# Reordering the DMA queue, the vector engine's per-step work, the attention score matmuls and the norm-factor broadcast in the two-segment trunk

A Trainium2 kernel in raw Bass, reviewed for correctness before it was run.

## The reference

~~~python
import math
import jax, jax.numpy as jnp
from jax import lax
import numpy as np
D_MODEL = 1024
BATCH = 1
SEQ = 1024
DEPTH = 2
CHUNK = 64
Q_BLOCK = 128
EPS = 1e-6
A_HEADS = D_MODEL // 128
A_HEAD_DIM = 64
A_V_DIM = 2 * A_HEAD_DIM
B_HEAD_DIM = 64
B_Q_HEADS = D_MODEL // B_HEAD_DIM
B_KV_HEADS = 4
B_GROUP = B_Q_HEADS // B_KV_HEADS
WINDOW = 128
WINDOW_CHUNKS = WINDOW // CHUNK
D_FF = 4 * D_MODEL
N_A = (DEPTH + 1) // 2
N_B = DEPTH - N_A
kernel_name = "yoco_diffattn_swa_sink_alibi_trunk"
def rms_norm(x, g):
    xf = x.astype(jnp.float32)
    y = xf * lax.rsqrt(jnp.mean(xf * xf, axis=-1, keepdims=True) + EPS)
    return (y * g.astype(jnp.float32)).astype(x.dtype)
def alibi_slopes(n_heads):
    i = jnp.arange(1, n_heads + 1, dtype=jnp.float32)
    return jnp.exp2(-8.0 * i / n_heads)
def sq_relu_mlp(h, w_up, w_down):
    u = jax.nn.relu(h @ w_up)
    return (u * u) @ w_down
def diff_attention(h, w_qkv, q_g, k_g, lq1, lk1, lq2, lk2, subln_g, w_o, lambda_init):
    b, s, _ = h.shape
    qk_w = A_HEADS * 2 * A_HEAD_DIM
    qkv = h @ w_qkv
    q = qkv[..., :qk_w].reshape(b, s, A_HEADS, 2, A_HEAD_DIM)
    k = qkv[..., qk_w:2 * qk_w].reshape(b, s, A_HEADS, 2, A_HEAD_DIM)
    v = qkv[..., 2 * qk_w:].reshape(b, s, A_HEADS, A_V_DIM)
    q = rms_norm(q, q_g) * (A_HEAD_DIM ** -0.5)
    k = rms_norm(k, k_g)
    f32 = jnp.float32
    lam = (jnp.exp(jnp.sum(lq1.astype(f32) * lk1.astype(f32)))
           - jnp.exp(jnp.sum(lq2.astype(f32) * lk2.astype(f32))) + lambda_init)
    slopes = alibi_slopes(A_HEADS)
    pos = jnp.arange(s)
    nqb = s // Q_BLOCK
    qb = jnp.moveaxis(q.reshape(b, nqb, Q_BLOCK, A_HEADS, 2, A_HEAD_DIM), 1, 0)
    def attend_block(args):
        q_blk, blk = args
        qpos = blk * Q_BLOCK + jnp.arange(Q_BLOCK)
        logits = jnp.einsum('bqhcd,bkhcd->bhcqk', q_blk, k).astype(f32)
        dist = jnp.abs(qpos[:, None] - pos[None, :]).astype(f32)
        allowed = (pos[None, :] // CHUNK) <= (qpos[:, None] // CHUNK)
        logits = logits - slopes[None, :, None, None, None] * dist
        logits = jnp.where(allowed, logits, -jnp.inf)
        p = jax.nn.softmax(logits, axis=-1)
        wts = p[:, :, 0] - lam * p[:, :, 1]
        return jnp.einsum('bhqk,bkhe->bqhe', wts.astype(v.dtype), v)
    o = lax.map(attend_block, (qb, jnp.arange(nqb)))
    o = jnp.moveaxis(o, 0, 1).reshape(b, s, A_HEADS, A_V_DIM)
    o = rms_norm(o, subln_g) * (1.0 - lambda_init)
    return o.reshape(b, s, A_HEADS * A_V_DIM) @ w_o
def shared_kv(h_stream, kv_norm_g, w_kv, k_g):
    b, s, _ = h_stream.shape
    kv = rms_norm(h_stream, kv_norm_g) @ w_kv
    kvw = B_KV_HEADS * B_HEAD_DIM
    k = kv[..., :kvw].reshape(b, s, B_KV_HEADS, B_HEAD_DIM)
    v = kv[..., kvw:].reshape(b, s, B_KV_HEADS, B_HEAD_DIM)
    return rms_norm(k, k_g), v
def swa_sink_attention(h, w_q, q_g, sinks, w_o, k, v):
    b, s, _ = h.shape
    nc = s // CHUNK
    wc = WINDOW_CHUNKS
    f32 = jnp.float32
    q = (h @ w_q).reshape(b, s, B_KV_HEADS, B_GROUP, B_HEAD_DIM)
    q = rms_norm(q, q_g) * (B_HEAD_DIM ** -0.5)
    qc = q.reshape(b, nc, CHUNK, B_KV_HEADS, B_GROUP, B_HEAD_DIM)
    pad = ((0, 0), (wc - 1, 0), (0, 0), (0, 0), (0, 0))
    kpad = jnp.pad(k.reshape(b, nc, CHUNK, B_KV_HEADS, B_HEAD_DIM), pad)
    vpad = jnp.pad(v.reshape(b, nc, CHUNK, B_KV_HEADS, B_HEAD_DIM), pad)
    kb = jnp.concatenate([kpad[:, j:j + nc] for j in range(wc)], axis=2)
    vb = jnp.concatenate([vpad[:, j:j + nc] for j in range(wc)], axis=2)
    c = jnp.arange(nc)
    qpos = c[:, None] * CHUNK + jnp.arange(CHUNK)[None, :]
    kpos = (c[:, None] - wc + 1) * CHUNK + jnp.arange(wc * CHUNK)[None, :]
    valid = kpos >= 0
    dist = jnp.abs(qpos[:, :, None] - kpos[:, None, :]).astype(f32)
    slopes = alibi_slopes(B_Q_HEADS).reshape(B_KV_HEADS, B_GROUP)
    logits = jnp.einsum('bnqhgd,bnkhd->bnhgqk', qc, kb).astype(f32)
    logits = logits - slopes[None, None, :, :, None, None] * dist[None, :, None, None, :, :]
    logits = jnp.where(valid[None, :, None, None, None, :], logits, -jnp.inf)
    sink = jnp.broadcast_to(sinks.astype(f32).reshape(1, 1, B_KV_HEADS, B_GROUP, 1, 1),
                            logits.shape[:-1] + (1,))
    p = jax.nn.softmax(jnp.concatenate([logits, sink], axis=-1), axis=-1)[..., :-1]
    o = jnp.einsum('bnhgqk,bnkhd->bnqhgd', p.astype(vb.dtype), vb)
    return o.reshape(b, s, B_Q_HEADS * B_HEAD_DIM) @ w_o
def setup_inputs(seed: int = 0) -> dict:
    key = jax.random.key(seed)
    ks = jax.random.split(key, 24)
    f32 = jnp.float32
    res_scale = (2.0 * DEPTH) ** -0.5
    def nrm(k, shape, scale):
        return jax.random.normal(k, shape, f32) * scale
    def gain(k, shape):
        return 1.0 + 0.05 * jax.random.normal(k, shape, f32)
    a_qkv_out = 2 * A_HEADS * 2 * A_HEAD_DIM + A_HEADS * A_V_DIM
    return {
        "x": jax.random.normal(ks[0], (BATCH, SEQ, D_MODEL), f32),
        "attn_norm_g": gain(ks[1], (DEPTH, D_MODEL)),
        "mlp_norm_g": gain(ks[2], (DEPTH, D_MODEL)),
        "a_w_qkv": nrm(ks[3], (N_A, D_MODEL, a_qkv_out), D_MODEL ** -0.5),
        "a_q_norm_g": gain(ks[4], (N_A, A_HEAD_DIM)),
        "a_k_norm_g": gain(ks[5], (N_A, A_HEAD_DIM)),
        "a_lambda_q1": nrm(ks[6], (N_A, A_HEAD_DIM), 0.1),
        "a_lambda_k1": nrm(ks[7], (N_A, A_HEAD_DIM), 0.1),
        "a_lambda_q2": nrm(ks[8], (N_A, A_HEAD_DIM), 0.1),
        "a_lambda_k2": nrm(ks[9], (N_A, A_HEAD_DIM), 0.1),
        "a_subln_g": gain(ks[10], (N_A, A_V_DIM)),
        "a_w_o": nrm(ks[11], (N_A, A_HEADS * A_V_DIM, D_MODEL), (A_HEADS * A_V_DIM) ** -0.5 * res_scale),
        "kv_norm_g": gain(ks[12], (D_MODEL,)),
        "w_kv": nrm(ks[13], (D_MODEL, 2 * B_KV_HEADS * B_HEAD_DIM), D_MODEL ** -0.5),
        "kv_k_norm_g": gain(ks[14], (B_HEAD_DIM,)),
        "b_w_q": nrm(ks[15], (N_B, D_MODEL, B_Q_HEADS * B_HEAD_DIM), D_MODEL ** -0.5),
        "b_q_norm_g": gain(ks[16], (N_B, B_HEAD_DIM)),
        "b_sinks": nrm(ks[17], (N_B, B_Q_HEADS), 1.0),
        "b_w_o": nrm(ks[18], (N_B, B_Q_HEADS * B_HEAD_DIM, D_MODEL), (B_Q_HEADS * B_HEAD_DIM) ** -0.5 * res_scale),
        "mlp_w_up": nrm(ks[19], (DEPTH, D_MODEL, D_FF), D_MODEL ** -0.5),
        "mlp_w_down": nrm(ks[20], (DEPTH, D_FF, D_MODEL), D_FF ** -0.5 * res_scale),
    }
def reference(x, attn_norm_g, mlp_norm_g, a_w_qkv, a_q_norm_g, a_k_norm_g, a_lambda_q1,
              a_lambda_k1, a_lambda_q2, a_lambda_k2, a_subln_g, a_w_o, kv_norm_g, w_kv,
              kv_k_norm_g, b_w_q, b_q_norm_g, b_sinks, b_w_o, mlp_w_up, mlp_w_down):
    k_sh = None
    v_sh = None
    for l in range(DEPTH):
        h = rms_norm(x, attn_norm_g[l])
        if l < N_A:
            lambda_init = 0.8 - 0.6 * math.exp(-0.3 * l)
            x = x + diff_attention(h, a_w_qkv[l], a_q_norm_g[l], a_k_norm_g[l],
                                   a_lambda_q1[l], a_lambda_k1[l], a_lambda_q2[l], a_lambda_k2[l],
                                   a_subln_g[l], a_w_o[l], lambda_init)
        else:
            j = l - N_A
            x = x + swa_sink_attention(h, b_w_q[j], b_q_norm_g[j], b_sinks[j], b_w_o[j], k_sh, v_sh)
        x = x + sq_relu_mlp(rms_norm(x, mlp_norm_g[l]), mlp_w_up[l], mlp_w_down[l])
        if l == N_A - 1:
            k_sh, v_sh = shared_kv(x, kv_norm_g, w_kv, kv_k_norm_g)
    return x
_drawn_inputs = setup_inputs
def setup_inputs(seed=0):
    import zlib
    import numpy as np
    out = dict(_drawn_inputs(seed))
    spreads = {}
    factors = {'a_q_norm_g': 3.183,
     'a_k_norm_g': 2.784,
     'a_lambda_q1': 5.37,
     'a_lambda_k2': 8.0,
     'kv_norm_g': 7.11,
     'kv_k_norm_g': 8.0,
     'b_q_norm_g': 8.0,
     'b_sinks': 8.0}
    for name, (base, spread) in spreads.items():
        noise = np.random.default_rng([zlib.crc32(name.encode()), seed]).standard_normal(out[name].shape)
        drawn = base * np.exp(spread * noise) if base else spread * noise
        out[name] = __import__('jax').numpy.asarray(drawn.astype(out[name].dtype))
    for name, factor in factors.items():
        out[name] = (out[name] * factor).astype(out[name].dtype)
    return out
~~~

## The kernel before

This version passed the check below.

Parts that the change does not touch are left out, as marked.

~~~python
from contextlib import ExitStack
import concourse.bass as bass
import numpy as np
from concourse import mybir
ALU = mybir.AluOpType
ACT = mybir.ActivationFunctionType
F32 = mybir.dt.float32
F32R = mybir.dt.float32r
I32 = mybir.dt.int32
AX_X = mybir.AxisListType.X
P = 128
D = 1024
S = 1024
KC = D // P
NB = S // P
HALF = S // 2
NH = D // P
HD = 64
KVH = 4
GRP = D // HD // KVH
CH = 64
FF = 4 * D
EPS = 1e-6
LAM0 = 0.8 - 0.6 * float(np.exp(-0.3 * 0))
NU = FF // (2 * P)
NP = 2 * NU
OPS = 7 * NP
SLICES = 4
SLOTS = ("A11", "S1", "S2", "A12", "S3", "A22", "S4")
UNITS = 4
LEAD = 4
HOME = {"A22": 0, "S4": 1, "S3": 2, "A12": 3, "A11": 4, "S1": 5, "S2": 6}
SPLITS = 7 * UNITS + 14 * SLICES
MASK = -1e30
LOWEST = -3.0e38
EARLY = (7, 3)
O_STEP = 4
CONSTS = 18
# ... lines 39 to 75 left out
def at_place(k):
# ... lines 77 to 81 left out
    return (n + 1, "A11") if j == 4 else (n, ("S1", "S2", "A12", "S3", "", "A22", "S4")[j])
def load_at(k):
    return [(s, h) for s in range(SLICES) for h in range(14)
            if product(NU + 4 * s - 1, SLOTS[h // 2]) + 1 == k]
# ... lines 86 to 88 left out
def trunk(nc, io):
    ctx = ExitStack()
    with ctx:
        def sb(name, shape, dt=F32, scope=ctx):
            return scope.enter_context(nc.sbuf_tensor(name, shape, dt))
        def sem(name):
            return ctx.enter_context(nc.semaphore(name))
# ... lines 96 to 215 left out
        score = [ctx.enter_context(nc.psum_tensor(f"score{i}", [P, 2 * HALF], F32)) for i in range(2)]
        proj = ctx.enter_context(nc.psum_tensor("proj", [P, HALF], F32))
        trb = [ctx.enter_context(nc.psum_tensor(f"trb{i}", [P, HALF], F32)) for i in range(2)]
        pv = ctx.enter_context(nc.psum_tensor("pv", [P, HALF], F32))
        bank = [[score[i][:, HALF * h:HALF * (h + 1)] for h in range(2)] for i in range(2)]
        x_dram = nc.dram_tensor("xT_dram", [P, KC, S], F32, kind="Internal").ap()
        u_dram = nc.dram_tensor("u_dram", [NU, P, 7, HALF], F32, kind="Internal").ap()
# ... lines 223 to 315 left out
        TILE = {(0, 0): 0, (0, 1): 4, (1, 0): 3, (1, 1): 6}
# ... lines 317 to 319 left out
        FINAL = ((0, 0, "P2"), (1, 1, "P5"), (1, 0, "P4"), (0, 1, "P3"))
# ... lines 321 to 347 left out
        def qkv_bank(h, s):
            return pv if isinstance(h, int) and h < 0 and s % 2 == 0 else proj
        def score_cols(j, lo):
            first = HALF * (j % 2) + 256 * (j // 2)
            return score[0][:, first + lo:first + 256]
        def uses_b(g, lag, proj_on, which):
            if isinstance(g, int) and g == 0:
                plan, _ = plan_b(0, 0, list(which), False)
                return plan
# ... lines 357 to 361 left out
        def _(sp):
# ... lines 363 to 367 left out
            small = [(gains[:, i + 1, :], src.rearrange("(c p) -> p c", p=P))
                     for i, src in enumerate((io["mlp_norm_g"][0], io["mlp_norm_g"][1],
                                              io["kv_norm_g"], io["attn_norm_g"][1]))]
            for i, src in enumerate((io["a_q_norm_g"][0], io["a_k_norm_g"][0], io["b_q_norm_g"][0], io["kv_k_norm_g"])):
                for half in range(2):
                    small.append((heads64[HD * half:HD * (half + 1), i:i + 1], src.rearrange("(p a) -> p a", a=1)))
            small.append((gsub[:, :], io["a_subln_g"][0].rearrange("(p a) -> p a", a=1)))
            for i, name in enumerate(("a_lambda_q1", "a_lambda_k1", "a_lambda_q2", "a_lambda_k2")):
                small.append((lam_in[:, i:i + 1], io[name][0].rearrange("(p a) -> p a", a=1)))
            small.append((sink_col[:, :], io["b_sinks"][0].rearrange("(p a) -> p a", a=1)))
# ... lines 378 to 398 left out
            def segment(seg):
                wo = w_out[seg].rearrange("(k p) n -> p k n", p=P)
                up = w_up[seg].rearrange("(kp j p) n -> p j kp n", j=2, p=P)
                def load_wo(i):
                    if i >= 2 or seg:
                        sp.wait_ge(w_lo_done, KC * seg + i - 1)
                    sp.dma_start(w_raw[i % 2], wo[:, :, P * i:P * (i + 1)]).then_inc(w_in[i % 2], 16)
                def load_pair(n):
                    if n < NU:
                        src = up[:, :, :, 256 * n:256 * (n + 1)]
                    else:
                        s, p = divmod(n - NU, 4)
                        src = w_down[seg][D * s:D * (s + 1), 256 * p:256 * (p + 1)].rearrange(
                            "(kp j p) n -> p j kp n", j=2, p=P)
                    for j in range(2):
                        sp.dma_start(w_quad[n % 2][:, j, :, :], src[:, j, :, :]).then_inc(wq_in[n % 2], 16)
                def load_unit(u):
                    for i in range(2):
                        for half in range(2):
                            sp.dma_start(quad[u % 2][:, TILE[i, half], :],
                                         x_dram[:, 2 * u + i, HALF * half:HALF * (half + 1)]).then_inc(quad_in[u % 2], 16)
                if seg == 0:
                    sp.wait_ge(qkv_ready, NH * NB)
                    for i in range(4):
                        sp.wait_ge(x_stored[i], 4 * 16)
                else:
                    sp.wait_ge(pb_ready, 6 * NB)
                load_wo(0)
                load_wo(1)
                sp.wait_ge(o_split, KC * (seg + 1))
                if seg:
                    sp.wait_ge(x_kept, 16 * 4)
                load_unit(0)
                load_pair(0)
                load_unit(1)
                for i in range(KC):
                    if i + 2 < KC:
                        load_wo(i + 2)
                    if i in (3, 5):
                        u = (i + 1) // 2
                        sp.wait_ge(op_split, unit_splits(seg, u - 2, 6))
                        load_unit(u)
                    for half in range(2):
                        sp.wait_ge(xs_ready, 16 * seg + 2 * i + half + 1)
                        sp.dma_start(x_dram[:, i, HALF * half:HALF * (half + 1)], xs[:, half, :])\
                            .then_inc(x_parked[half], 16)
                    if i == KC - 2:
                        sp.wait_ge(w_lo_done, KC * (seg + 1))
                        load_pair(1)
                def load_refill(s, h):
                    slot, v = divmod(h, 2)
                    if h == 0:
                        for i in range(2):
                            sp.wait_ge(u_first[i], 16 * (NU // 2 * seg + 2 * s + 2))
                            sp.wait_ge(u_stored[i], 16 * (NU // 2 * seg + 2 * s + 2))
                    sp.wait_ge(prod, products(seg, NU + 4 * s - 1, SLOTS[slot]))
                    sp.dma_start(refill_place(h, 1).bitcast(F32),
                                 u_dram[UNITS * s + 2 * v:UNITS * s + 2 * v + 2, :, slot, :].rearrange("u p n -> p u n"))\
                        .then_inc(raw_in[h], 16)
                def load_xT(c):
                    sp.dma_start(xT[:, c, :], x_dram[:, c, :]).then_inc(xT_in[c], 16)
                def store_out(m):
                    p, t = divmod(m, 4)
                    i, half, _ = FINAL[t]
                    sp.wait_ge(out_staged, m + 1)
                    sp.dma_start(
                        io["out"][0].rearrange("(h b p) d -> p h b d", h=2, p=P)[:, half, :, P * (2 * p + i):P * (2 * p + i + 1)],
                        ss[:, HALF * (m % 2):HALF * (m % 2 + 1)].rearrange("p (b d) -> p b d", d=P))\
                        .then_inc(out_done[m % 2], 16)
                def store_first(n):
                    sp.wait_ge(u_scaled, NU * seg + n + 1)
                    sp.dma_start(u_dram[n, :, 0, :], quad[n % 2][:, 0, :]).then_inc(u_first[n % 2], 16)
                def store_rest(n):
                    sp.wait_ge(u_summed, 4 * NU * seg + 4 * (n + 1))
                    sp.dma_start(u_dram[n, :, 1:7, :], quad[n % 2][:, 1:7, :]).then_inc(u_stored[n % 2], 16)
                for k in range(OPS + 6):
                    n, j = divmod(k, 7)
                    if j == 3 and n + 2 < NP:
                        sp.wait_ge(wop_split, products(seg, n, "S4"))
                        load_pair(n + 2)
                    for s, h in load_at(k):
                        load_refill(s, h)
                    if j == 5 and 1 <= n < NU:
                        store_rest(n - 1)
                    if j == 2 and 1 <= n < NU:
                        store_first(n - 1)
                    if k == 7 * NU + 7:
                        store_first(NU - 1)
                    if k == 7 * NU + 9:
                        store_rest(NU - 1)
                    if k == 7 * NU - 10:
                        for i in range(2):
                            sp.wait_ge(x_parked[i], 16 * KC * (seg + 1))
                        load_xT(0)
                    if k == 7 * NU + 1:
                        sp.wait_ge(u_first[0], 16 * (NU // 2) * (seg + 1))
                        sp.wait_ge(u_stored[0], 16 * (NU // 2) * (seg + 1))
                        load_xT(1)
                    if k == 7 * NU + 4:
                        load_xT(2)
                        load_xT(3)
                    if k == 7 * NU + 9:
                        sp.wait_ge(u_first[1], 16 * (NU // 2) * (seg + 1))
                        sp.wait_ge(u_stored[1], 16 * (NU // 2) * (seg + 1))
                        load_xT(4)
                        load_xT(5)
# ... lines 505 to 507 left out
                    for i in range(NP - 4, NP):
                        for t, when in enumerate((5, 7, 8, 9)):
                            if seg == 1 and k == 7 * i + when + 3:
                                store_out(4 * (i % 4) + t)
# ... lines 512 to 536 left out
        def _(pool):
# ... lines 538 to 547 left out
            def neg_distance(dist, junk, n, base, masks):
# ... lines 549 to 555 left out
                pool.tensor_tensor(dist, dist, junk, ALU.add)
                for rows, cols in masks:
                    pool.drain()
                    last = pool.memset(dist[rows, cols], MASK)
                return last
            neg_distance(dist_a[:, :], p0[1][:, :], S, S - P, [(slice(0, CH), slice(S - CH, S))]).then_inc(made3, 1)
            def split_early(seg):
                hi, lo = a_hi, a_lo
# ... lines 564 to 714 left out
        def _(act):
# ... lines 716 to 738 left out
            def head(h, par, attn, tail, qkv, more):
                uses = uses_a(h, attn, tail, qkv)
                hq = h + 1
                for s in range(NB):
# ... lines 743 to 764 left out
                    if qkv:
# ... lines 766 to 769 left out
                        copy(v_parts[1 - par][:, s, 0, :], rows[:, 256:384], row_r[:, s:s + 1])
                        copy(qk2[:, s % 4, :], rows[:, 0:256]).then_inc(qkv_copied, 1)
                        if squares:
                            act.drain()
# ... lines 774 to 777 left out
                    if ("pair", s) in uses:
# ... lines 779 to 781 left out
                        copy(qT_hi[:, cols], trb[b][:, 0:256])
                        copy(kT_hi[kp][:, cols], trb[b][:, 256:512], one(k_gain, h if s == 1 else hq)).then_inc(pair_hi, 1)
                    if s == NB - 1 and more:
                        wa_split(h + 2)
# ... lines 786 to 973 left out
            def raw_and_squares(n, dst, red):
# ... lines 975 to 977 left out
                rows = proj_bank(n)[:, 0:256]
                nc.scalar.activation(sq_b[:, :], rows, ACT.Square).then_inc(sqb_done, 1)
                copy(dst, rows).then_inc(pb_free, 1)
            act.wait_ge(ss_sum, 2)
            for s in range(NB):
# ... lines 983 to 991 left out
            def steps(g, lag, proj_on, which, more=True):
                uses = uses_b(g, lag, proj_on, which)
                for s in which:
# ... lines 995 to 1014 left out
                    if s >= 3 or lag:
# ... lines 1016 to 1018 left out
                        dst = oT[:, bass.ds(g_o * 2, 2), P * o_t:P * (o_t + 1)]
                        copy(dst, score[1][:, HALF:HALF + 256].rearrange("p (a n) -> p a n", a=2)).then_inc(ot_free, 1)
                    if ("k", 0) in uses and s == 0:
                        for b in range(2):
# ... lines 1023 to 1038 left out
        def _(dve):
# ... lines 1040 to 1097 left out
            def head(h, par, attn, tail, qkv, more):
                uses = uses_a(h, attn, tail, qkv)
                hq = h + 1
                for s in range(NB):
                    t = h * NB + s
                    keys = P * (s + 1)
                    if attn:
                        for c, p in ((0, p0[s % 2]), (1, p1)):
                            if c and not qkv:
                                dve.wait_ge(mixed, t)
                            dve.wait_ge(scores_ready, t * 2 + c + 1)
                            dve.sem_inc(dve_passed, 1)
                            nc.vector.tensor_tensor_reduce(
                                out=p[:, 0:keys], in0=score[c][:, 0:keys], in1=dist_a[:, S - keys:S],
                                scale=1.0, scalar=LOWEST, op0=ALU.add, op1=ALU.max,
                                accum_out=mx_a[:, c:c + 1]).then_inc(score_max, 1)
                        dve.wait_ge(score_max, t * 2 + 2)
                        nc.vector.tensor_scalar(nm_a[:, :], mx_a[:, :], one(slopes, h), -1.0, ALU.mult, ALU.mult)\
                            .then_inc(nm_ready, 1)
# ... lines 1117 to 1146 left out
                    if ("pair", s) in uses:
# ... lines 1148 to 1150 left out
                        low(kT_lo[kp][:, cols], trb[b][:, 256:512], kT_hi[kp][:, cols], one(k_gain, h if s == 1 else hq))\
                            .then_inc(kT_done, 1)
                        low(qT_lo[:, cols], trb[b][:, 0:256], qT_hi[:, cols]).then_inc(tr_free[b], 1)
                    if s == 1 and tail:
                        o_factors(h, 1 - par)
# ... lines 1156 to 1197 left out
            def segment(seg):
# ... lines 1199 to 1249 left out
                def up_add(n, m):
                    dve.wait_ge(u_copied, 4 * NU * seg + 4 * n + (1, 3, 2)[m])
                    dve.wait_ge(prod, products(seg, n, ("A12", "S1", "S4")[m]))
                    ps = (score[1][:, HALF * (n % 2):HALF * (n % 2 + 1)], trb[n % 2][:, :], trb[n % 2][:, :])[m]
                    tile = quad[n % 2][:, (0, 6, 4)[m], :]
                    add(tile, ps, tile).then_inc(u_added, 1)
# ... lines 1256 to 1273 left out
                        minus(q[:, T4, :], q[:, 3, :], q[:, T2, :]).then_inc(u_summed, 1)
                def refill_lo(s, h):
                    dve.wait_ge(op_hi, refill_splits(seg, s, h))
                    low(refill_place(h, 1), refill_place(h, 1).bitcast(F32), refill_place(h, 0)).then_inc(op_split, 1)
                def down_add(n, which):
                    kind, i, half = {"P1": ("A11", 0, 0), "P6": ("S2", 0, 1), "P2": ("A12", 0, 0), "P7": ("S3", 1, 1),
                                     "P5": ("S1", 1, 1), "P4": ("A22", 1, 0), "P3": ("S4", 0, 1)}[which]
                    ps = (score[1][:, HALF * (n % 2):HALF * (n % 2 + 1)] if which == "P2" else
                          trb[n % 2][:, :] if which in ("P5", "P3") else score[0][:, HALF * (n % 2):HALF * (n % 2 + 1)])
                    c = 2 * (n % 4) + i
                    x_c = xT[:, c, HALF * half:HALF * (half + 1)]
                    if n < NU + 4:
                        dve.wait_ge(xT_in[c], 16 * (seg + 1))
                    dve.wait_ge(prod, products(seg, n, kind))
                    if which in ("P2", "P5", "P3"):
                        dve.wait_ge(y_added, y_count(seg, n, {"P2": "P1", "P5": "P7", "P3": "P6"}[which]))
                    add(x_c, ps, x_c).then_inc(y_added, 1)
                def last_lo(n, t):
                    i, half, _ = FINAL[t]
                    cols = slice(HALF * half, HALF * (half + 1))
                    c = 2 * (n % 4) + i
                    dve.wait_ge(b_hi_done, 4 * (n % 4) + (t if n == NP - 1 else (0, 3, 2, 1).index(t)) + 1)
                    low(b_lo[:, c, cols], xT[:, c, cols], b_hi[:, c, cols]).then_inc(b_split, 1)
                for k in range(OPS + 6):
                    for n in range((k - 16) // 7, k // 7 + 1):
                        at = k - 7 * n
                        if 0 <= n < NU:
                            if at in (4, 6, 8):
                                up_add(n, at // 2 - 2)
                            later = 5 if n == NU - 1 else 0
                            for m, when in enumerate((7, 9, 9, 9)):
                                if at == when + later:
                                    up_scale(n, m)
                            if at in (10 + later, 11 + later):
                                up_sums(n, at - 10 - later)
                        elif NU <= n < NP:
                            for which, when in (("P1", 1), ("P6", 3), ("P2", 4), ("P7", 5), ("P5", 6), ("P4", 7), ("P3", 8)):
                                if at == when:
                                    down_add(n, which)
                    if k < 4:
                        for u in (2, 3):
                            unit_lo(u, 3 + k)
                    if k + LEAD < OPS:
                        op_of_weights(k + LEAD)
                    if k == 4:
                        factors()
                    for s, h in refill_at(k):
                        refill_lo(s, h)
                    if seg == 0:
# ... lines 1323 to 1332 left out
            def norms(t, s):
                n = t + NB
                vec, out = chain_b[s % 4], rstd_q[s % 4][:, :]
                dve.wait_ge(sqb_done, n + 1)
                nc.vector.tensor_reduce(stat_m[:, 0:4], sq_b[:, :].rearrange("p (a d) -> p a d", d=HD), AX_X,
                                        ALU.add).then_inc(redb_done, 1)
                if not isinstance(t, int) or t >= 4:
                    dve.wait_ge(qb_normed, t - 3)
                dve.wait_ge(redb_done, n + 1)
                nc.vector.tensor_scalar(vec[:, :], stat_m[:, 0:4], 1.0 / HD, msq[:, s % NB:s % NB + 1],
                                        ALU.mult, ALU.add)
                rsqrt_guess(dve, out, vec, 4).then_inc(rstdb, 1)
            for s in range(NB):
                dve.wait_ge(sqb_done, s + 1)
                nc.vector.tensor_reduce(stat_k[:, 4 * s:4 * s + 4], sq_b[:, :].rearrange("p (a d) -> p a d", d=HD),
                                        AX_X, ALU.add).then_inc(redb_done, 1)
                if s == 3:
# ... lines 1350 to 1353 left out
            for s in range(NB):
                nc.vector.tensor_scalar(chain_k[:, 4 * s:4 * s + 4], stat_k[:, 4 * s:4 * s + 4], 1.0 / HD,
                                        msq[:, s:s + 1], ALU.mult, ALU.add)
            rsqrt_guess(dve, rstd_k[:, :, :].rearrange("p a b -> p (a b)"), chain_k, NB * KVH).then_inc(rstdb, 1)
            for s in range(NB):
                dve.wait_ge(vb_hi_done, s + 1)
                low(vb[:, s, :, 1, :], proj_bank(NB + s)[:, 0:256].rearrange("p (a d) -> p a d", d=HD),
                    vb[:, s, :, 0, :], row_r[:, s:s + 1]).then_inc(pb_free, 1)
            def steps(g, lag, proj_on, which, more=True):
                uses = uses_b(g, lag, proj_on, which)
                for s in which:
                    t = g * NB + s
                    prev = (s >= 1 or lag) and (proj_on or s == 0)
                    if prev:
                        par = (s - 1) % 2
                        dve.wait_ge(qt_hi, t)
                        low(qTb_lo[par][:, :, :].rearrange("p a n -> p (a n)"), score[1][:, 0:256],
                            qTb_hi[par][:, :, :].rearrange("p a n -> p (a n)")).then_inc(qt_free, 1)
                    for b in range(2):
# ... lines 1373 to 1398 left out
                    if (s >= 2 or lag) and (proj_on or s < 2):
# ... lines 1400 to 1410 left out
                        nc.vector.tensor_tensor(osb[par][:, :, :], osum[:, :, :],
                                                rc_b[:, :].unsqueeze(2).to_broadcast([P, GRP, HD]), ALU.mult)\
                            .then_inc(osb_ready, 1)
                    if ("k", 0) in uses and s == 0:
# ... lines 1415 to 1429 left out
        def _(pe):
            def mm(out, a, b, start, stop, **kw):
                return nc.tensor.matmul(out, a, b, start=start, stop=stop, **kw)
            def three(out, a, b, start, stop, **kw):
                mm(out, a[0], b[0], start, False, **kw)
                mm(out, a[0], b[1], False, False, **kw)
                return mm(out, a[1], b[0], False, stop, **kw)
            pe.wait_ge(made2, 1)
            for n in range(2 * KC):
# ... lines 1439 to 1447 left out
            def small_products():
                pe.wait_ge(sinks_done, 1)
                mm(proj[:, 0:2], ones[0:HD, :], lam_pr[:, :], True, True)
                mm(proj[:, 16:32], ones[0:16, :], sink_dg[:, :], True, True).then_inc(small_mm, 1)
            def bank_for(b, before):
                if not isinstance(before, int) or before > 0:
                    pe.wait_ge(tr_free[b], before)
            def transpose_weights(uses, s, block_s, tw):
                pe.wait_ge(mixed, tw + 1)
                for i in range(lag_banks(block_s)):
                    b, before, n = uses["lag", s, i]
                    bank_for(b, before)
                    for kc in range(4 * i, min(4 * i + 4, block_s + 1)):
                        last = nc.tensor.transpose(trb[b][:, P * (kc - 4 * i):P * (kc - 4 * i + 1)],
                                                   p0[block_s % 2][:, P * kc:P * (kc + 1)], ident[:, :])
                    last.then_inc(tr_ready, 1)
            def values(uses, s, block_s, done, vp):
                for i in range(lag_banks(block_s)):
                    b, before, _ = uses["lag", s, i]
                    pe.wait_ge(tr_free[b], before + 1)
                if block_s % 2 == 0 and (not isinstance(done, int) or done > 0):
                    pe.wait_ge(pv_free, done)
                at = 2 * P * (block_s % 2)
                for kc in range(block_s + 1):
                    v = v_parts[vp][:, kc, :, :].rearrange("p a n -> p (a n)")
                    mm(pv[:, at:at + 2 * P], wT_hi[:, kc, :], v, kc == 0, False)
                    last = mm(pv[:, at:at + 2 * P], wT_lo[:, kc, :], v, False, kc == block_s)
                last.then_inc(pv_ready, 1)
            def transpose_outputs(uses, done, par):
                pe.wait_ge(o_normed, done)
                for i in range(2):
                    b, before, _ = uses["o", i]
                    bank_for(b, before)
                    for s in range(4):
                        last = nc.tensor.transpose(trb[b][:, P * s:P * (s + 1)], head_out[par][:, 4 * i + s, :], ident[:, :])
                    last.then_inc(tr_ready, 1)
            def head(h, par, attn, tail, qkv, more):
                uses = uses_a(h, attn, tail, qkv)
                for s in range(NB):
                    t = h * NB + s
                    if attn:
                        if s % 2 == 0:
                            pe.wait_ge(kT_done, h * 4 + s // 2 + 1)
                        for c in range(2):
                            rows = slice(HD * c, HD * (c + 1))
                            if not isinstance(h, int) or h or s:
                                pe.wait_ge(score_max, t * 2 + c - 1)
                            for k0 in range(0, P * (s + 1), HALF):
                                k1 = min(k0 + HALF, P * (s + 1))
                                q = slice(P * s, P * (s + 1))
                                last = three(score[c][:, k0:k1], (qT_hi[rows, q], qT_lo[rows, q]),
                                             (kT_hi[par][rows, k0:k1], kT_lo[par][rows, k0:k1]), True, True)
                            last.then_inc(scores_ready, 1)
                    lag = ("lag", s, 0) in uses
                    if lag:
                        transpose_weights(uses, s, (s - 1) % NB, t - 1)
                    if qkv:
                        if not isinstance(h, int) or h >= 0:
                            pe.wait_ge(qkv_free, t + NB)
                        elif s >= 2:
                            pe.wait_ge(qkv_free, s - 1)
                        elif s == 1:
                            pe.wait_ge(row_stats, 1)
                        for k in range(KC):
                            if s == 0 and k % 2 == 0:
                                pe.wait_ge(wa_lo_done, h * 4 + 4 + k // 2 + 1)
                            tok = slice(P * s, P * (s + 1))
                            last = three(qkv_bank(h, s)[:, 0:384], (a_hi[:, k, tok], a_lo[:, k, tok]),
                                         (wa_hi[:, k, :], wa_lo[:, k, :]), k == 0, k == KC - 1)
                        last.then_inc(qkv_ready, 1)
                        if isinstance(h, int) and h < 0 and s == 0:
                            small_products()
                    if ("pair", s) in uses:
                        b, before, _ = uses["pair", s]
                        pe.wait_ge(qk_normed, h * 4 + 4 + s // 2)
                        bank_for(b, before)
                        for i in range(4):
# ... lines 1525 to 1532 left out
            def panel_products(slot, x_hi, x_lo, k):
# ... lines 1534 to 1536 left out
                if k == KC - 1:
                    for i in range(2):
                        three(out[i], (w_h, w_l), xs[i], False, True).then_inc(panel_half, 1)
                    return
                for i in range(2):
                    mm(out[i], w_h, xs[i][0], k == 0, False)
                    mm(out[i], w_h, xs[i][1], False, False)
                for i in range(2):
                    last = mm(out[i], w_l, xs[i][0], False, False)
                return last
            run_heads(pe, head)
            transpose_weights(last_uses, 0, NB - 1, NH * NB - 1)
            values(last_uses, 0, NB - 1, NH * 4 - 1, 1)
            pe.wait_ge(score_max, 2 * NH * NB)
            for slot in range(2):
                pe.wait_ge(w_lo_done, slot + 1)
# ... lines 1553 to 1557 left out
            def segment(seg):
# ... lines 1559 to 1567 left out
                def sum_squares():
                    pe.wait_ge(ss_added, 18 + 36 * seg)
                    for b in range(NB):
                        last = mm(proj[:, b:b + 1], ss[:, P * b:P * (b + 1)], ones[:, 0:1], True, True)
                    last.then_inc(ss_sum, 1)
                def spread_factors():
                    pe.wait_ge(r2_diag, seg + 1)
                    for half in range(2):
                        mm((proj, pv)[half][:, :], ones[:, :], ss[:, HALF * half:HALF * (half + 1)], True, True)\
                            .then_inc(r2_made, 1)
                def transpose_out(n, t):
# ... lines 1579 to 1588 left out
                def bank_of(n, kind):
                    if kind in ("S1", "S4"):
                        return trb[n % 2][:, :]
                    return score[1 if kind == "A12" else 0][:, HALF * (n % 2):HALF * (n % 2 + 1)]
                def wait_bank(n, kind):
                    if kind in ("A11", "S1", "A12"):
# ... lines 1595 to 1605 left out
                        if kind == "S4":
                            pe.wait_ge(u_added, 3 * NU * seg + 3 * n + 2)
                        else:
                            pe.wait_ge(u_copied, 4 * NU * seg + 4 * n + {"S2": 1, "S3": 2, "A22": 3}[kind])
                    else:
                        pe.wait_ge(y_added, y_count(seg, n, {"S2": "P1", "S3": "P6", "A22": "P7", "S4": "P5"}[kind]))
                for k in range(OPS):
                    n, kind = at_place(k)
                    slot = SLOTS.index(kind)
                    pe.wait_ge(wop_split, OPS * seg + k + 1)
                    wait_bank(n, kind)
                    if n >= NU and n % 4 == 0:
                        pe.wait_ge(op_split, refill_splits(seg, (n - NU) // 4, 2 * slot + 1))
                    for kp in range(4):
                        if n == 0:
                            pe.wait_ge(op_split, unit_splits(seg, kp, slot))
                        cols = slice(P * kp, P * (kp + 1))
                        last = three(bank_of(n, kind), (w_part(kind, 0)[:, cols], w_part(kind, 1)[:, cols]),
                                     (x_part(slot, kp, 0), x_part(slot, kp, 1)),
                                     kp == 0 and kind in ("A11", "S1", "A12"),
                                     kp == 3, skip_group_check=kind in ("S2", "S3", "A22", "S4"))
                    last.then_inc(prod, 1)
                    if k == 3:
                        sum_squares()
                    if k == 5:
                        spread_factors()
                    for n in range(NP - 4, NP - 1):
                        for t, when in enumerate((5, 7, 8, 9)):
                            if seg == 1 and k == 7 * n + when:
                                transpose_out(n, t)
                if seg == 1:
                    for t in range(4):
                        transpose_out(NP - 1, t)
            segment(0)
            def project(job, s, between=None):
                n = job * NB + s
                if not isinstance(job, int) or n >= 2 * NB:
                    pe.wait_ge(pb_free, n)
                elif n >= 2:
                    pe.wait_ge(pb_free, n - 1)
                for k in range(KC):
                    if s == 0:
                        pe.wait_ge(wb_lo_done, job * KC + k + 1)
                        if isinstance(job, int) and job == 0:
                            pe.wait_ge(b_split, 2 * k + 2 if k < KC - 2 else 15)
                    elif s == 1 and k == 0 and isinstance(job, int) and job == 0:
                        pe.wait_ge(b_split, 16)
                    tok = slice(P * s, P * (s + 1))
                    if k == KC - 2 and between:
                        between()
                    last = three(proj_bank(n)[:, 0:256], (b_hi[:, k, tok], b_lo[:, k, tok]),
                                 (wb_hi[:, k, :], wb_lo[:, k, :]), k == 0, k == KC - 1)
                last.then_inc(pb_ready, 1)
            project(0, 0)
            pe.wait_ge(ss_added, 36)
            for b in range(NB):
                last = mm(proj[:, b:b + 1], ss[:, P * b:P * (b + 1)], ones[:, 0:1], True, True)
            last.then_inc(ss_sum, 1)
            pe.wait_ge(sums_read, 1)
# ... lines 1665 to 1667 left out
            def steps(g, lag, proj_on, which, more=True):
                uses = uses_b(g, lag, proj_on, which)
                for s in which:
                    t = g * NB + s
                    prev = (s >= 1 or lag) and (proj_on or s == 0)
                    def transpose_q():
                        pe.wait_ge(qb_normed, t)
                        if not isinstance(g, int) or t >= 2:
                            pe.wait_ge(qt_free, t - 1)
                        for a in range(2):
                            last = nc.tensor.transpose(score[1][:, P * a:P * (a + 1)],
                                                       qraw_b[(s - 1) % 4][:, P * a:P * (a + 1)], ident[:, :])
                        last.then_inc(qt_ready, 1)
                    def transpose_both():
                        if prev:
                            transpose_q()
                        if (s >= 2 or lag) and (proj_on or s < 2):
                            pe.wait_ge(expb_done, t - 1)
                            for b in range(2):
                                if ("p", s, b) not in uses:
                                    continue
                                before = uses["p", s, b]
                                if not isinstance(before, int) or before > 0:
                                    pe.wait_ge(bm_free[b], before)
                                for j in range(GRP):
# ... lines 1693 to 1699 left out
                    if prev:
                        par, blk = (s - 1) % 2, (s - 1) % NB
                        pe.wait_ge(qt_free, t)
                        if not isinstance(g, int) or t >= 2:
                            pe.wait_ge(sb_max, t - 1)
                        if s == 1:
                            for b in range(2):
                                pe.wait_ge(bm_free[b], uses["k", b] + 1)
                        lo = P if blk == 0 else CH
                        keys = slice(P * (blk - 1) + lo, P * (blk + 1))
                        for j in range(GRP):
                            rows = slice(HD * (j % 2), HD * (j % 2 + 1))
# ... lines 1712 to 1758 left out
_INS = ["x", "attn_norm_g", "mlp_norm_g", "a_w_qkv", "a_q_norm_g", "a_k_norm_g", "a_lambda_q1", "a_lambda_k1",
        "a_lambda_q2", "a_lambda_k2", "a_subln_g", "a_w_o", "kv_norm_g", "w_kv", "kv_k_norm_g", "b_w_q",
        "b_q_norm_g", "b_sinks", "b_w_o", "mlp_w_up", "mlp_w_down"]
def kernel(**inputs):
# ... lines 1763 to 1768 left out
    for name in _INS:
        a = _np.ascontiguousarray(inputs[name])
        arrays[f"in_{name}"] = a
        io[name] = nc.dram_tensor(f"in_{name}", a.shape, _mybir.dt.from_np(a.dtype), kind="ExternalInput").ap()
    io["out"] = nc.dram_tensor("out", (1, S, D), F32, kind="ExternalOutput").ap()
# ... lines 1774 to 1777 left out
~~~

## The change

The change removes stalls from several in-order queues. Segment 0 fetches output-projection panels 2 and 3 before the wait for the last attention output, and refills go out ahead of the next weight pair. The vector engine serves the newest pair first within a step, so a ready product does not sit behind an older pair's later one. The score matmuls alternate between the two 64-row components so that both halves of the array work together, and the spread of the norm factors moves two products later, when its input should be ready.

~~~diff
--- before.py
+++ after.py
@@ -424,16 +424,19 @@
                 else:
                     sp.wait_ge(pb_ready, 6 * NB)
                 load_wo(0)
                 load_wo(1)
+                if seg == 0:
+                    load_wo(2)
+                    load_wo(3)
                 sp.wait_ge(o_split, KC * (seg + 1))
                 if seg:
                     sp.wait_ge(x_kept, 16 * 4)
                 load_unit(0)
                 load_pair(0)
                 load_unit(1)
                 for i in range(KC):
-                    if i + 2 < KC:
+                    if i + 2 < KC and (seg or i >= 2):
                         load_wo(i + 2)
                     if i in (3, 5):
                         u = (i + 1) // 2
                         sp.wait_ge(op_split, unit_splits(seg, u - 2, 6))
@@ -472,13 +475,13 @@
                     sp.wait_ge(u_summed, 4 * NU * seg + 4 * (n + 1))
                     sp.dma_start(u_dram[n, :, 1:7, :], quad[n % 2][:, 1:7, :]).then_inc(u_stored[n % 2], 16)
                 for k in range(OPS + 6):
                     n, j = divmod(k, 7)
-                    if j == 3 and n + 2 < NP:
+                    for s, h in load_at(k):
+                        load_refill(s, h)
+                    if j == (5 if n == NU - 1 else 3) and n + 2 < NP:
                         sp.wait_ge(wop_split, products(seg, n, "S4"))
                         load_pair(n + 2)
-                    for s, h in load_at(k):
-                        load_refill(s, h)
                     if j == 5 and 1 <= n < NU:
                         store_rest(n - 1)
                     if j == 2 and 1 <= n < NU:
                         store_first(n - 1)
@@ -1294,9 +1297,9 @@
                     c = 2 * (n % 4) + i
                     dve.wait_ge(b_hi_done, 4 * (n % 4) + (t if n == NP - 1 else (0, 3, 2, 1).index(t)) + 1)
                     low(b_lo[:, c, cols], xT[:, c, cols], b_hi[:, c, cols]).then_inc(b_split, 1)
                 for k in range(OPS + 6):
-                    for n in range((k - 16) // 7, k // 7 + 1):
+                    for n in range(k // 7, (k - 16) // 7 - 1, -1):
                         at = k - 7 * n
                         if 0 <= n < NU:
                             if at in (4, 6, 8):
                                 up_add(n, at // 2 - 2)
@@ -1487,18 +1490,19 @@
                     t = h * NB + s
                     if attn:
                         if s % 2 == 0:
                             pe.wait_ge(kT_done, h * 4 + s // 2 + 1)
-                        for c in range(2):
-                            rows = slice(HD * c, HD * (c + 1))
-                            if not isinstance(h, int) or h or s:
-                                pe.wait_ge(score_max, t * 2 + c - 1)
-                            for k0 in range(0, P * (s + 1), HALF):
-                                k1 = min(k0 + HALF, P * (s + 1))
-                                q = slice(P * s, P * (s + 1))
-                                last = three(score[c][:, k0:k1], (qT_hi[rows, q], qT_lo[rows, q]),
-                                             (kT_hi[par][rows, k0:k1], kT_lo[par][rows, k0:k1]), True, True)
-                            last.then_inc(scores_ready, 1)
+                        if not isinstance(h, int) or h or s:
+                            pe.wait_ge(score_max, t * 2)
+                        q = slice(P * s, P * (s + 1))
+                        for k0 in range(0, P * (s + 1), HALF):
+                            k1 = min(k0 + HALF, P * (s + 1))
+                            for i, (qT, kT) in enumerate(((qT_hi, kT_hi), (qT_hi, kT_lo), (qT_lo, kT_hi))):
+                                for c in range(2):
+                                    rows = slice(HD * c, HD * (c + 1))
+                                    last = mm(score[c][:, k0:k1], qT[rows, q], kT[par][rows, k0:k1], i == 0, i == 2)
+                                    if i == 2 and k1 == P * (s + 1):
+                                        last.then_inc(scores_ready, 1)
                     lag = ("lag", s, 0) in uses
                     if lag:
                         transpose_weights(uses, s, (s - 1) % NB, t - 1)
                     if qkv:
@@ -1626,9 +1630,9 @@
                                      kp == 3, skip_group_check=kind in ("S2", "S3", "A22", "S4"))
                     last.then_inc(prod, 1)
                     if k == 3:
                         sum_squares()
-                    if k == 5:
+                    if k == 7:
                         spread_factors()
                     for n in range(NP - 4, NP - 1):
                         for t, when in enumerate((5, 7, 8, 9)):
                             if seg == 1 and k == 7 * n + when:
~~~

## The check

The check is the build for the chip, then a run in the instruction-level simulator with its race detector on. The run must end, and the outputs must be finite and agree with the reference within bounds. The ways it can end:

A. it passes
B. a data race: two accesses to the same memory (SBUF, PSUM or DRAM) that nothing orders, a PSUM bank conflict among them
C. a semaphore race: a wait that different increments can meet, or an increment or clear that is not ordered with a wait and can change what the wait sees
D. deadlock or hang: instructions wait on each other for ever, whether the build finds the cycle, the simulator stops, or the run times out
E. NaN or inf turns up in an output or on the way
F. wrong values: finite, but they differ from the reference by more than the check allows
G. a read of memory that was never written or still holds another tile's data, or an access out of bounds
H. the build refuses the kernel: no space, an operand or instruction that the hardware rules do not allow, or a check of the builder such as low-precision accumulation
I. the chip stops the program with an error

## The review, before the run

**Score matmuls.** The wait is now `score_max >= t * 2`, so both components of block t-1 have been reduced before either score tensor is overwritten. `score[0]` and `score[1]` occupy different banks, so the interleaved accumulation groups do not clear each other's written-bits (Trainium skill, PSUM page).
- `i == 2 and k1 == P * (s + 1)` holds once per component, c=0 first, which matches the vector engine's `t * 2 + c + 1`. This holds at s=3 (k1=512) and s=7 (k1=1024).
- The term order hi·hi, hi·lo, lo·hi is kept.
- The reduction of block t-1 needs nothing the PE issues after it. Safe.

**Early panels.** `load_wo(2)` and `load_wo(3)` still wait for `w_lo_done` 1 and 2, so `w_raw` is free. The PE itself waits for those two splits at the start of the output projection. The guard `(seg or i >= 2)` skips exactly the two moved loads. Safe.

**Refill before pair.** With A11 of pair 0 as product 0, S1(n) is product 7n+1 and S4(n) is 7n+7.
- Pair 17 is now issued at k=110, after products up to S3(15), number 109, and `wop_split >= 113`. Its first use is product 117.
- For n=19, the S2 refill waits for product 135, while pair 21 is first used at 145. No cycle.
- Refills keep their own `prod` wait, which covers the PE's reads of the overwritten place.

**`spread_factors` at k=7.** Products 6 and 7 need `u_copied` 3 and `u_added` 2. The second is produced at vector step 6, before `up_scale(0, 0)` at step 7. The visible code has no cycle.

**Reversed vector loop, up half.** The set of n is unchanged. The swaps there are `up_add(n+1, 0)` with `up_sums(n, 1)`, and at the seam `down_add` with the work of pair 15. They use different semaphores and tiles, and none waits on the operation it overtakes.

**Reversed vector loop, down half.** This place deserves the least trust. P3 runs at `at == 8` and P1 at `at == 1`, so P3(n) and P1(n+1) share step 7n+8 and both increment `y_added`. They now run in the opposite order.

The diff does not touch `y_count`. If it follows the old order, then with m = n-16 it gives P3(n) = 7(m+1) and P1(n+1) = 7(m+1)+1. Now the 7th increment is P1(17) and the 8th is P3(16). A wait for "P3(16) done" at 7 can pass before P3(16) has read `trb[0]` or updated its `xT` half.

Consumers in view:
- `down_add` waits on P1, P7 and P6 remain met in program order: P7 and P6 keep their counts, and P1 only comes earlier.
- PE S2(n+1) waits for 7(m+1)+1, which also includes P3(n). P3(n) needs only S4(n), an earlier product, so there is no deadlock.
- S1(n+2), which reuses the `trb` bank, follows S2(n+1) on the PE and is covered.
- `transpose_out(n, 3)` at k=7n+9 follows S2(n+1), so it is covered too.
- The last pair has no successor, so its P3 stays at 112.

Consumers out of view are the segment 0 split into `b_hi`, the squares for the next norm and the `x_kept` stores. They read `xT` for pairs 28 to 30 on other queues. The order `(0, 3, 2, 1)` in `last_lo` shows that the P3 tile is split second for those pairs, so its producer very likely waits on P3's count.

For pair 29 that count is 98, now reached by P1(30), while P3(29) is number 99. The tile `xT[:, 2, 512:1024]` could then be read while the vector engine adds into it. Only a separate wait that transitively covers S2(n+1), or a later vector step, would order the two. No visible line supplies one for every reader.

Numerics, shapes and dtypes are otherwise unchanged.

Chances: A 0.39, B 0.48, C 0.02, D 0.05, E 0.01, F 0.03, G 0.01, H 0.01, I 0.00.

Forecast: B

## The result

The version failed with a data race.

~~~text
RaceCondition: Single-core race (core 0)
WRITE(xT) without proper synchronization with prior op READ(xT) which is Activation instruction #1141, but this WRITE is only synchronized with Activation instructions through #1135.
Prior Instruction I-5814 : ACT Activation wait:S[y_added]>=91 out=[dt.float32@st1_set+512:[[1024, 128], [1, 512]]] in=[dt.float32@xT_set+512:[[8192, 128], [1, 512]], 0, 1, 0] func=ActivationFunctionType.Square  update:S[x_sq]++1
Current Instruction I-11204 : DVE TensorTensor wait:S[y_added]>=86 out=[dt.float32@xT_set+512:[[8192, 128], [1, 512]]] in=[dt.float32@trb0_set:[[512, 128], [1, 512]], dt.float32@xT_set+512:[[8192, 128], [1, 512]]] op=AluOpType.add  update:S[y_added]++1
~~~

## The repair

A later version passed the same check. Against the failing version:

~~~diff
--- before.py
+++ after.py
@@ -1292,19 +1292,19 @@
                         dve.wait_ge(y_added, y_count(seg, n, {"P2": "P1", "P5": "P7", "P3": "P6"}[which]))
                     add(x_c, ps, x_c).then_inc(y_added, 1)
                 def last_lo(n, t):
                     i, half, _ = FINAL[t]
                     cols = slice(HALF * half, HALF * (half + 1))
                     c = 2 * (n % 4) + i
                     dve.wait_ge(b_hi_done, 4 * (n % 4) + (t if n == NP - 1 else (0, 3, 2, 1).index(t)) + 1)
                     low(b_lo[:, c, cols], xT[:, c, cols], b_hi[:, c, cols]).then_inc(b_split, 1)
                 for k in range(OPS + 6):
-                    for n in range(k // 7, (k - 16) // 7 - 1, -1):
+                    for n in sorted(range((k - 16) // 7, k // 7 + 1), key=lambda n: (n < NU, n)):
                         at = k - 7 * n
                         if 0 <= n < NU:
                             if at in (4, 6, 8):
                                 up_add(n, at // 2 - 2)
                             later = 5 if n == NU - 1 else 0
                             for m, when in enumerate((7, 9, 9, 9)):
                                 if at == when + later:
                                     up_scale(n, m)
                             if at in (10 + later, 11 + later):
~~~

## Why

**The fault.** It lies in the new pair order of the vector engine's step loop:

`for n in range(k // 7, (k - 16) // 7 - 1, -1):`

In the down half each pair adds seven times into `xT`, and each add increments `y_added`. The order within a pair is P1 at step offset 1, then P6, P2, P7, P5, P4, and P3 at offset 8. P3 of pair n and P1 of pair n+1 therefore fall in the same step, `7n + 8`. The old ascending order issued P3(n) first, and the new order issues P1(n+1) first. The waits on `y_added` are still counted in the old order.

**The message, by numbers.**
- The write adds `trb0` into `xT` at offset 512. That is chunk c = 0, second half. `trb` serves P5 and P3, and of those two only P3 writes half 1 with i = 0.
- c = 0 requires n % 4 = 0. Twelve earlier down pairs give 84 increments, so in the old order P1(28) is 85, and P6(28) is 86. The write waits for `S[y_added]>=86`, which fits P3 of pair 28 in segment 0. Counts in segment 1 would lie above 112 if they accumulate.
- P2, P7, P5 and P4 of pair 28 are 87 to 90. In the old order P3(28) is 91.
- The ACT Square of the same 512 columns waits for `S[y_added]>=91`, so it means "after P3(28)".
- At step 204 the new loop runs P1(29) first, and that becomes increment 91. P3(28) becomes 92.

The window is real. `at_place` puts A11 of the next pair before A22 and S4 of the current one. By the time P4(28) has passed its wait on A22(28), the product for P1(29) is done as well. P3(28) must still wait for S4(28). Increment 91 therefore arrives early, and ACT squares the tile before P3's term is added. The checker sees that read first. It then sees P3's write, which is ordered only with earlier ACT instructions.

**The repair.** The one changed line sorts with `key=lambda n: (n < NU, n)`. Down pairs come first in ascending order, so P3(n) again precedes P1(n+1), P3(28) is again 91, and the Square's wait means what it says. Up pairs follow, also ascending. This is a cure, because the write now comes before the increment the reader waits for. At the seam, down work still goes ahead of the remaining up work.

The earlier panel loads, the refill order, the interleaved score matmuls and the later `spread_factors` are untouched by the repair. They are in the version that passed, so they did not cause the failure.

**Not settled.** The repair also undoes the reversal among up pairs, and no run shows whether that reversal alone was safe. The lines of `y_count` and of the Square's issuer are left out, so their counting is inferred from the 86 and 91 in the message. Pairs 29 and 30 have the same swap, but the run stopped before showing them.

## On a chip

It can do harm: ACT and the vector engine run independently, and the Square's wait can be met before P3(28) has added its term, so the norm can be computed from squares that lack P3's term. This rests on the code's issue order and on the Trainium skill's architecture page, which says engines synchronize only through semaphores; no chip run is shown.

## The review in hindsight

The forecast was right, and for the right reason. The deciding step was numbering the increments across the boundary between pairs: "Now the 7th increment is P1(17) and the 8th is P3(16)", preceded by the remark that the diff leaves `y_count` alone.

It then listed readers of `xT` on other queues, "the squares for the next norm" among them, and that is the reader the tool names. Its worked example was pair 29 with count 98. The run tripped one pair earlier, at pair 28 with count 91, by the same arithmetic.

One step could have been firmer. The review left A at 0.39 because a covering wait might stand in lines left out. The visible `at_place` line and the P4 wait already show that P1(29) is ready while P3(28) must wait for S4(28), so without such a covering wait nothing orders the read after P3(28). The phrase "while the vector engine adds into it" names one possible overlap, for pair 29; in the run, at pair 28, the read came before the add.

## What to carry to other kernels

When a change reorders instructions that increment one shared counting semaphore, renumber the increments and check every wait on that semaphore, including those on other engines. A wait for a count means a particular instruction only as long as the issue order stays the same. Check the boundary between loop trips first, where the last operation of one trip and the first of the next share a step. Ordering that survives on the incrementing engine and on one consumer proves nothing for another reader, unless that reader has a wait that transitively covers it.
